# A change to a kernel

A Trainium2 kernel in raw Bass. Each change is traced through the code before it is run; then its result is given, and at the end why.

## The inputs

From the reference program:

~~~python
D_MODEL = 1024
BATCH = 1
SEQ = 256
DEPTH = 1
DEC_BATCH = 8
DEC_SEQ = 8
PAST_LEN = 2048
PAGE_SIZE = 128
N_META = 16
D_MIX = D_MODEL
C_A = D_MIX // 2
HEAD_A = 64
H_A = C_A // HEAD_A
C_B = D_MIX - C_A
CONV_W = 31
D_DECAY_LORA = 64
D_AAA_LORA = 64
D_GATE_LORA = 128
SHIFT_COLS = 3 * C_A + D_DECAY_LORA + D_AAA_LORA + D_GATE_LORA
IN_COLS = SHIFT_COLS + 2 * C_B
N_EXPERTS = 32
TOP_K = 4
D_FF = D_MODEL
SWIGLU_LIMIT = 7.0
SWIGLU_ALPHA = 1.702
MOE_BLOCK = 128
RMS_EPS = 1e-5
LN_EPS = 1e-5
GN_EPS = 64e-5
kernel_name = "rwkv7_conformer_conv_moe_hybrid_step"
~~~

The reference program's inputs, by name, type and shape:

~~~text
x_prompt: float32 [1, 256, 1024]
x_sample: float32 [8, 8, 1024]
state_wkv: float32 [1, 8, 8, 64, 64]
state_shift: float32 [1, 8, 1792]
state_conv: float32 [1, 8, 30, 512]
meta_tokens: float32 [16, 1024]
norm_mix: float32 [1, 1024]
w_in: float32 [1, 1024, 2816]
tshift_mu: float32 [1, 1792]
decay_w0: float32 [1, 512]
decay_w2: float32 [1, 64, 512]
iclr_a0: float32 [1, 512]
iclr_a2: float32 [1, 64, 512]
gate_g2: float32 [1, 128, 512]
k_k: float32 [1, 512]
k_a: float32 [1, 512]
r_k: float32 [1, 8, 64]
lnx_w: float32 [1, 512]
lnx_b: float32 [1, 512]
glu_b: float32 [1, 1024]
dw_weight: float32 [1, 31, 512]
dw_bias: float32 [1, 512]
conv_ln_w: float32 [1, 512]
conv_ln_b: float32 [1, 512]
w_out: float32 [1, 1024, 1024]
norm_ffn: float32 [1, 1024]
w_router: float32 [1, 1024, 32]
b_router: float32 [1, 32]
w_gate: float32 [1, 32, 1024, 1024]
b_gate: float32 [1, 32, 1024]
w_up: float32 [1, 32, 1024, 1024]
b_up: float32 [1, 32, 1024]
w_down: float32 [1, 32, 1024, 1024]
b_down: float32 [1, 32, 1024]
norm_final: float32 [1024]
~~~

## The kernel

This version passes the check below. Parts that the changes do not touch are left out, as marked.

~~~python
from contextlib import ExitStack
import concourse.bass as bass
from concourse import mybir
ALU = mybir.AluOpType
ACT = mybir.ActivationFunctionType
AX = mybir.AxisListType
F32 = mybir.dt.float32
BF16 = mybir.dt.bfloat16
I32 = mybir.dt.int32
U32 = mybir.dt.uint32
P = 128
DM = 1024
# ... lines 13 to 32 left out
UNITS_IN = 11
UNITS_OUT = 4
UPRE = UNITS_IN + UNITS_OUT
C = 64
# ... lines 37 to 44 left out
def build(nc, a):
    ctx = ExitStack()
    with ctx:
# ... lines 48 to 50 left out
        def lsem(name):
            stage_sems.append(nc.alloc_semaphore(name))
            return stage_sems[-1]
# ... lines 54 to 128 left out
        unit_used = sem("unit_used")
# ... lines 130 to 137 left out
        def load_unit(sp, t):
            if 4 <= t < UNITS_IN:
                sp.wait_ge(unit_used, t - 3)
# ... lines 141 to 220 left out
        x_in = [lsem(f"x_in{i}") for i in range(3)]
# ... lines 222 to 230 left out
        R = {n: lsem("mix_" + n) for n in names}
# ... lines 232 to 234 left out
        def wait_block(eng, n):
            if half_of[n]:
                eng.wait_ge(unit_used, unit_of[n] + 1)
# ... lines 238 to 257 left out
        def load_vectors(eng, first, last):
            for k in range(first, last):
# ... lines 260 to 265 left out
        with nc.Block() as block:
            @block.sync
            def _(sp):
# ... lines 269 to 302 left out
                sp.wait_ge(unit_used, 8)
                for t in range(UNITS_IN, UPRE):
# ... lines 305 to 465 left out
            def _(pe):
# ... lines 467 to 491 left out
                def project(n, between={}):
# ... lines 493 to 502 left out
                    for c in range(KC):
                        if n == 0:
                            pe.wait_ge(R["hT_ready"], c + 1)
                        if c in between:
                            between[c]()
                        mm = M.matmul(bank[:, n % 4, 0:NT], w[:, c, b * P:b * P + P], hT[:, c, :],
                                      start=(c == 0), stop=(c == KC - 1))
                    mm.then_inc(unit_used if b else R["proj_first"], 1)
# ... lines 511 to 604 left out
            def _(dve):
# ... lines 606 to 616 left out
                for i, (t0, n) in enumerate(TILES):
                    if i == 1:
                        continue
# ... lines 620 to 790 left out
                for j in range(4):
                    last = V.scalar_tensor_tensor(rkT[:, j, :], rT[:, j, :], vecA[:, V_RK + j:V_RK + j + 1],
# ... lines 793 to 856 left out
        S = {n: lsem("scan_" + n) for n in names}
# ... lines 858 to 1001 left out
        def scan_pe(pe):
# ... lines 1003 to 1126 left out
            def each(b, lhs, rhs, n_out, n_free, first, last, o=0):
                for j in range(NPAIR):
                    for i in range(2):
                        mm = M.matmul(bank1(b, o)[64 * i:64 * i + n_out, j, 0:n_free], lhs(i, j), rhs(i, j),
                                      start=(first and j == 0), stop=(last and j == NPAIR - 1))
                return mm
            def four_ways(b, lhs, rhs, to, first, last):
                for j in range(NPAIR):
                    for i in range(2):
                        mm = M.matmul(bank[side(to(i, j)), b + j % 2, C * (j // 2):C * (j // 2) + C], lhs(i, j), rhs(i, j),
                                      start=(first and j < 2), stop=(last and j >= 2))
# ... lines 1138 to 1157 left out
            def update_z(c, b, first):
                p, q, n, ts = chunk(c)
                return each(b, lambda i, j: KB[c][:, j, i, :], lambda i, j: VU[p][:, i, q, j, :],
                            64, C, first, True)
            def output_y(c, b, first):
                p, q, n, ts = chunk(c)
                return each(b, lambda i, j: VU[p][:, i, q, j, :], lambda i, j: SC[:, c, j, i, 0, 0:n],
                            64, n, first, True)
# ... lines 1166 to 1248 left out
        def scan_dve(dve):
# ... lines 1250 to 1279 left out
            for k in range(2):
                last = V.tensor_tensor(KBH[:, :, k].rearrange("p j (s t) -> p j s t", t=SL),
# ... lines 1282 to 1288 left out
            def products(s, left, right):
                n = 16 // s
                t = at_word(31616, 256)[:, 0:n * s * s * s].rearrange("p (n r c k) -> p n r c k", r=s, c=s, k=s)
                for k in range(s):
                    last = V.tensor_tensor(t[:, :, :, :, k], left[:, :, :, k:k + 1].broadcast_to([P, n, s, s]),
# ... lines 1294 to 1297 left out
            def products8(left, right):
                for m in range(2):
                    last = V.tensor_tensor(t8[:, m], left[:, m].unsqueeze(3).broadcast_to([P, 8, 8, 8]),
# ... lines 1301 to 1321 left out
            first, second = products8(x[:, :, 0:8, 0:8], y[:, :, 0:8, 8:16])
            link(V.scalar_tensor_tensor(invp[:, 0:128].rearrange("p (x c) -> p x c", c=8), first, -1.0, second,
                                        ALU.mult, ALU.subtract))
            first, second = products8(p8, x[:, :, 8:16, 8:16])
            link(V.tensor_tensor(x[:, :, 0:8, 8:16], first.rearrange("p (n r) c -> p n r c", n=2),
                                 second.rearrange("p (n r) c -> p n r c", n=2), ALU.add))
# ... lines 1328 to 1392 left out
        aT = at_word(3584, 4, 2, C)
# ... lines 1394 to 1398 left out
        xg = at_word(5504, 512)
# ... lines 1400 to 1423 left out
        over = [7424]
        def bit(*shape, dt=F32):
            n = 1
            for d in shape:
                n *= d
            v = at_word(over[0], *shape, dt=dt)
            over[0] += (n + 1) // 2 if dt == BF16 else n
            assert over[0] <= 8000
            return v
        logits = bit(3, NE)
        best = bit(3, 8)
        left = bit(3, NE)
        top = bit(3, 8)
        ex = bit(3, NE)
        esum = bit(3)
        erec = bit(3)
        mask = bit(3, NE, dt=BF16)
        cnt, extra, incA, incB, exc = bit(NE), bit(NE), logits[:, 0, :], logits[:, 1, :], logits[:, 2, :]
        eps = small[:, 48:49]
        eps_fin = small[:, 49:50]
        gcol = small[:, 52:53]
        F = {n: lsem("f_" + n) for n in [
            "x_in", "bias_raw", "wr_in", "gffn_in", "gfin_in", "bias_in",
            "ysum_done", "ysum_ready", "ymean_done", "y_centered", "y_squared", "yvar_done", "yroot_ready", "yinv_ready", "ybc_done",
            "y_scaled", "yT_ready", "dstep",
            "zp_done", "zp_ready", "zx_ready", "xy_done", "x2_ready", "xsq_ready", "ssq_done", "lg_done", "lg4_ready", "sq4_ready",
            "acc_turned", "acc_ready", "ms_ready", "rms_ready", "wrg_ready", "ssum_done", "logits_done",
            "rstd_ready", "h_ready", "gat_done", "xg_ready", "bdown_in", "gt_turned", "gt_ready",
            "zp_turned", "zp_copied", "top_ready", "ex_ready", "mask_ready", "rank_done", "tab_ready", "bias_split",
            "p_ready", "pg_ready", "esel_ready", "x_done", "x_ready", "g_done", "u_done",
            "t1_ready", "sg_ready", "act_ready", "a_turned", "aT_ready", "ys_ready", "pgt_done",
            "pgt_ready", "cmb_done", "cmb_read", "mstep", "pstep", "eps_set", "fin_sq", "gcol_ready", "y1_ready", "yr_ready", "y2_ready", "y3_ready",
            "act_half", "a_half_turned", "aT_half", "fin_root", "fin_ready", "over_added"]}
        BIG = 2 * UNIT
        EU, NSLOT, GROUP = 6, 8, 4
        NGROUP = NE // GROUP
        PEEL = 2
        PER = EU * GROUP
        assert NSLOT == RING
        landed = unit_landed
# ... lines 1464 to 1469 stand in the diff
        FREED_BY = [0, 0, 0, 0, 0, UNITS_IN + 2, UNITS_IN + 4, UNITS_IN + 4]
        def counter(it, group=1, r=0):
            def at(m, c):
                return it * (group * m) + (r * m + c)
            return at
        def unit_tile(k):
            s = BIG_SLOT[k % NSLOT]
            v = in_ring(BIG * s, BIG, 1)[:, :, 0] if s < 4 else at_word(EXT_AT[s - 4], BIG)
            return v.rearrange("p (c n) -> p c n", n=DM)
        def unit_src(e, n):
            w = a[("w_gate", "w_up", "w_down")[n // 2]][0][bass.ds(e, 1)]
            return w.rearrange("o (u p q) n -> u p (o q) n", u=2, q=4)[n % 2]
        def start_unit(sp, e, k):
            sp.dma_start(unit_tile(k), unit_src(e, k % EU)).then_inc(landed[k % NSLOT], 16)
        CMB_BANKS = [5, 4, 3, 2, 6, 7]
        LAST_BANKS = [5, 4, 3, 0, 6, 7]
        ROW_TURNS = [(0, 0, 7), (0, 1, 1), (1, 0, 0), (1, 1, 5), (0, 2, 2), (1, 2, 4)]
        def out_rows(cc):
            t = UNITS_IN + OUT_ORDER.index(cc // 2)
            return slot(t, DM)[:, cc % 2, :]
        def project_z(pe, d, first=4, last=8):
            if d == 0 and first == 4:
                pe.wait_ge(S["zT_ready"], 4)
                wait_unit(pe, UNITS_IN)
                wait_unit(pe, UNITS_IN + 1)
            if d >= 2:
                pe.wait_ge(F["zp_ready"], d - 1)
            for cc in range(first, last):
                mm = nc.tensor.matmul(bank[:, (d + 1) % 2, 0:NT], out_rows(cc)[:, P * d:P * d + P], zT[:, cc - 4, :],
                                      start=(cc == 4), stop=(cc == 7))
                if d == KC - 1 and cc == 5:
                    mm.then_inc(unit_used, 1)
            if last == 8:
                mm.then_inc(F["zp_done"], 1)
        def over_blocks(eng, body, after):
            n_over = eng.value_load(blocktab[0:1, NBLK:NBLK + 1], min_val=0, max_val=NOVER)
            with eng.If(n_over > 0):
                with eng.Fori(NE, NE + NOVER) as it:
                    with eng.If(n_over > it - NE):
                        body(it)
                after()
        fin_junk = unit_tile(6).rearrange("p c n -> p (c n)")[:, 0:DM]
        with nc.Block() as block:
            @block.sync
            def _(sp):
                scan_sp(sp)
                sp.wait_ge(S["y5_done"], 1)
                sp.dma_start(flat(xTk), xt_dram).then_inc(F["x_in"], 16)
                sp.wait_ge(S["w_done"], 5)
                sp.dma_start(wr, a["w_router"][0].rearrange("(c p) e -> p c e", c=KC)).then_inc(F["wr_in"], 16)
                sp.dma_start(brow, a["b_router"].broadcast_to([P, NE])).then_inc(F["wr_in"], 16)
                sp.dma_start(gffn2, a["norm_ffn"][0].rearrange("(c p) -> p c", c=KC),
                             allow_slow_non_contiguous=True).then_inc(F["wr_in"], 16)
                for u in range(2):
                    sp.dma_start(gffn.rearrange("p (q h) -> p h q", q=4)[:, u],
                                 a["norm_ffn"][0].rearrange("(u p q) -> u p q", u=2, q=4)[u],
                                 allow_slow_non_contiguous=True).then_inc(F["gffn_in"], 16)
                sp.wait_ge(F["zp_copied"], 1)
                sp.dma_start(a["wkv_prompt"][0, 0].rearrange("(j h) v k -> (h v) j k", h=2), zpT)\
                    .then_inc(out_stored, 16)
                sp.dma_start(gfin, a["norm_final"].rearrange("(o d) -> o d", o=1).broadcast_to([P, DM]))\
                    .then_inc(F["gfin_in"], 16)
                sp.wait_ge(S["y_read"], 5)
                sp.wait_ge(S["s_ready"], 5)
                sp.wait_ge(S["zT_ready"], 4)
                for k in range(NSLOT):
                    if FREED_BY[k]:
                        sp.wait_ge(unit_used, FREED_BY[k])
                    start_unit(sp, k // EU, k)
                w = unit_src(NSLOT // EU, NSLOT % EU)
                sp.wait_ge(F["ssq_done"], 2)
                sp.dma_start(spare, w[:, 0, :]).then_inc(early_landed, 16)
                for c in range(1, 4):
                    sp.wait_ge(first_quarter, c)
                    sp.dma_start(unit_tile(NSLOT)[:, c - 1, :], w[:, c, :])\
                        .then_inc(landed[0] if c == 3 else early_landed, 16)
                w = unit_src((NSLOT + 1) // EU, (NSLOT + 1) % EU)
                for c in range(4):
                    if c < 3:
                        sp.wait_ge(first_quarter, 3 + c + 1)
                    else:
                        sp.wait_ge(unit_used, UPRE + 2)
# ... lines 1552 to 1557 stand in the diff
                    for k in range(PER):
                        sp.wait_ge(unit_used, it * PER + (UPRE + k - NSLOT + 1))
                        start_unit(sp, it * GROUP + k // EU, k)
                for k in range(PER):
                    sp.wait_ge(unit_used, (NGROUP - 1) * PER + (UPRE + k - NSLOT + 1))
                    if k < PER - 3:
                        start_unit(sp, NE - GROUP + k // EU, k)
                    else:
                        w = a["w_up" if k == PER - 3 else "w_down"][0][NE - 1].rearrange("(u p q) n -> u p q n", u=2, q=4)
                        rows = 4 // PIECES[k]
                        for i in range(PIECES[k]):
                            sp.dma_start(unit_tile(k)[:, rows * i:rows * i + rows, :],
                                         w[0 if k == PER - 2 else 1][:, rows * i:rows * i + rows, :])\
                                .then_inc(piece_landed[k][i - 1] if i else landed[k % NSLOT], 16)
                def body(it):
                    e = sp.value_load(blocktab[0:1, bass.ds(it, 1)], min_val=0, max_val=NE - 1)
                    sp.wait_ge(unit_used, it * EU + UPRE)
                    for n in range(EU):
                        start_unit(sp, e, n)
                sp.wait_ge(F["tab_ready"], 1)
                def again():
                    sp.wait_ge(F["fin_ready"], 6)
                over_blocks(sp, body, again)
                for i in range(3):
                    sp.wait_ge(F["fin_ready"], i + 1)
                    if i == 0:
                        sp.dma_start(a["y_prompt"][0, 0:P - META, :], fin[META:P, 0, :]).then_inc(out_stored, 16)
                    elif i == 1:
                        sp.dma_start(a["y_prompt"][0, P - META:2 * P - META, :], fin[:, 1, :])\
                            .then_inc(out_stored, 16)
                    else:
                        sp.dma_start(a["y_sample"].rearrange("s t d -> (s t) d"), fin[META:META + NSA, 2, :])\
                            .then_inc(out_stored, 16)
                sp.wait_ge(out_stored, 16 * (stores[0] + 17 + 4))
            @block.gpsimd
            def _(pool):
                scan_pool(pool)
# ... lines 1595 to 1608 left out
            def _(act):
# ... lines 1610 to 1650 left out
                def take_rows(n):
                    act.wait_ge(F["gat_done"], n)
                    A.copy(xg, bank[:, 5, :]).then_inc(F["xg_ready"], 1)
                act.wait_ge(F["bias_split"], 1)
                act.wait_ge(F["gat_done"], 1)
                A.copy(xg[:, 0:256], bank[:, 1, 0:256]).then_inc(F["xg_ready"], 1)
                act.wait_ge(F["top_ready"], 1)
                A.activation(ex, ex, ACT.Exp).then_inc(F["ex_ready"], 1)
                act.wait_ge(out_stored, 16 * (stores[0] + 17))
                for i, (t0, n) in enumerate(TILES):
                    A.activation(h[0:n, i, :], acc[0:n, i, :], ACT.Identity, scale=small[0:n, 28 + i:29 + i])\
                        .then_inc(F["h_ready"], 1)
                def sigmoid(at):
                    act.wait_ge(F["t1_ready"], at(1, 1))
                    A.activation(sg, t1, ACT.Sigmoid, scale=ALPHA).then_inc(F["sg_ready"], 1)
                def take_act(at):
                    act.wait_ge(F["a_turned"], at(1, 1))
                    A.copy(aT.rearrange("p m h s -> p (m h s)"), bank[:, 4, :]).then_inc(F["aT_ready"], 1)
                def take_down(at, skipped=0):
                    act.wait_ge(F["gcol_ready"], at(1, 1 - skipped))
                    act.wait_ge(unit_used, at(EU, UPRE + EU))
                    A.activation(y1, bank[:, 2, :], ACT.Identity, scale=gcol).then_inc(F["y1_ready"], 1)
                    act.wait_ge(F["yr_ready"], at(1, 1 - skipped))
                    A.copy(y2, yr).then_inc(F["y2_ready"], 1)
                def take_last(at):
                    act.wait_ge(F["a_half_turned"], 1)
                    A.copy(aT[:, 0:2].rearrange("p m h s -> p (m h s)"), bank[:, 0, 0:2 * P]).then_inc(F["aT_half"], 1)
                    act.wait_ge(F["a_turned"], at(1, 1))
                    A.copy(aT[:, 2:4].rearrange("p m h s -> p (m h s)"), bank[:, 1, 2 * P:4 * P])\
                        .then_inc(F["aT_ready"], 1)
                    act.wait_ge(F["pgt_done"], at(1, 1))
                    A.copy(PgT, bank[:, 3, 0:NT]).then_inc(F["pgt_ready"], 1)
                    act.wait_ge(F["eps_set"], 1)
                    A.activation(small[:, 50:51], eps_fin, ACT.Sqrt)
                    act.wait_ge(unit_used, at(EU, UPRE + EU))
                    A.copy(yr, bank[:, 2, :]).then_inc(F["ys_ready"], 1)
                def body(at, first=False, last=False):
                    sigmoid(at)
# ... lines 1689 to 1699 stand in the diff
                    take_rows(at(1, 2))
                    sigmoid(at)
                    take_act(at)
                    take_down(at, skipped=1)
                for r in range(PEEL):
                    body(counter(0, GROUP, r), first=(r == 0))
                with act.Fori(0, NGROUP - 1) as it:
                    for r in range(PEEL, PEEL + GROUP):
                        body(counter(it, GROUP, r))
                for r in range(PEEL, GROUP):
                    body(counter(NGROUP - 1, GROUP, r), last=(r == GROUP - 1))
                def norm(i, rows):
                    n = TILES[i][1]
                    A.activation(fin_junk[0:n, :].rearrange("p (h d) -> p h d", h=2), rows, ACT.Square,
                                 accum_out=small[0:n, 40 + i:41 + i]).then_inc(F["fin_sq"], 1)
                def sums(i):
                    return acc[0:TILES[i][1], i, :].rearrange("p (h d) -> p h d", h=2)
                def root(i, k):
                    n = TILES[i][1]
                    act.wait_ge(F["fin_sq"], k)
                    A.activation(small[0:n, 36 + i:37 + i], small[0:n, 40 + i:41 + i], ACT.Sqrt,
                                 bias=eps_fin[0:n, :], scale=1.0 / DM).then_inc(F["fin_root"], 1)
                for i in range(3):
                    if i < 2:
                        act.wait_ge(F["cmb_read"], 6 * (NE - 2) + 2 * i + 2)
                        norm(i, sums(i))
                    else:
                        act.wait_ge(F["cmb_done"], 6 * (NE - 1))
                        norm(i, bank[0:TILES[i][1], 6:8, :])
                    root(i, i + 1)
                act.wait_ge(F["tab_ready"], 1)
                def again():
                    act.wait_ge(F["over_added"], 1)
                    for i in range(3):
                        norm(i, sums(i))
                        root(i, 4 + i)
# ... lines 1736 to 1740 left out
            def _(pe):
# ... lines 1742 to 1778 left out
                def router(group):
                    for c in range(4 * group, 4 * group + 4):
# ... lines 1781 to 1785 left out
                        if c == 4:
                            mm.then_inc(unit_used, 1)
# ... lines 1788 to 1802 left out
                for d in range(KC):
# ... lines 1804 to 1807 left out
                    for cc in range(4):
                        if d == 0:
                            pe.wait_ge(F["yT_ready"], cc + 1)
                        mm = M.matmul(bank[:, (d + 1) % 4, 0:NT], out_rows(cc)[:, P * d:P * d + P], yT[:, cc, :],
                                      start=(cc == 0), stop=(cc == 3))
                        if (d, cc) in ((0, 0), (KC - 1, 1)):
                            mm.then_inc(unit_used, 1)
                        if cc == 3:
# ... lines 1816 to 1819 left out
                router(1)
                pe.wait_ge(F["lg4_ready"], 1)
                for i, (t0, n) in enumerate(TILES):
                    mm = M.matmul(bank[0:n, 6, NE * i:NE * i + NE], lg4[:, t0:t0 + n], expert_row,
                                  start=True, stop=True)
                mm.then_inc(F["logits_done"], 1)
                pe.wait_ge(F["sq4_ready"], 1)
                for i, (t0, n) in enumerate(TILES):
                    mm = M.matmul(bank[0:n, 6, NE * 3 + i:NE * 3 + i + 1], sq4[:, t0:t0 + n], ones[:, 0:1],
                                  start=True, stop=True)
                mm.then_inc(F["ssum_done"], 1)
                for k in range(2, 6):
                    turn_rows(k)
                def idle_product(n):
                    for hb in range(n):
                        M.matmul(bank[64 * (hb % 2):64 * (hb % 2) + 64, 7, :], ones[:, 0:C], acc[:, 0, 0:512],
                                 start=True, stop=True)
                pe.wait_ge(F["acc_ready"], 3)
                idle_product(1)
                pe.wait_ge(F["mask_ready"], 1)
                for i, (t0, n) in enumerate(TILES):
                    o = bank[:, 3, NE * i:NE * i + NE]
                    for k in range(i):
                        M.matmul(o, onesbf, mask[:, k, :], start=(k == 0), stop=False)
                    M.matmul(o, tribf[0:n, :], mask[0:n, i, :], start=(i == 0), stop=True)
                for i, (t0, n) in enumerate(TILES):
                    mm = M.matmul(bank[:, 3, NE * 3:NE * 4], onesbf[0:n, :], mask[0:n, i, :],
                                  start=(i == 0), stop=(i == 2))
                mm.then_inc(F["rank_done"], 1)
                idle_product(2)
                def gather(rows, sel):
                    for i, (t0, m) in enumerate(TILES):
                        for hb in range(2):
                            mm = M.matmul(bank[64 * hb:64 * hb + 64, 5, :], sel[0:m, i, :],
                                          rows[0:m, i, 512 * hb:512 * hb + 512], start=(i == 0), stop=(i == 2))
                    mm.then_inc(F["gat_done"], 1)
                def turn(src, b, ms=range(4)):
# ... lines 1857 to 1864 stand in the diff
                        if early and k in (NSLOT, NSLOT + 1):
                            pe.wait_ge(early_landed, 96)
                        w = unit_tile(k)
                        for c in range(4):
                            cc = 4 * u + c
                            rows = w[:, c, :]
                            if early and k == NSLOT:
                                rows = w[:, c - 1, :] if c else spare
                            if final and k in PIECES and c and c % (4 // PIECES[k]) == 0:
                                pe.wait_ge(piece_landed[k][c // (4 // PIECES[k]) - 1], 16)
                            if final and w3 == 2 and cc == 2:
# ... lines 1876 to 1882 stand in the diff
                                              rows[:, 512 * hb:512 * hb + 512], start=(cc == 0),
                                              stop=(w3 == 2 and cc == KC - 1))
                        mm.then_inc(unit_used, 1)
                    if w3 == 0:
                        pe.wait_ge(F["esel_ready"], at(1, 1))
                    if w3 < 2:
                        for hb in range(2):
                            mm = M.matmul(bank[64 * hb:64 * hb + 64, b, :], esel[0:3 * NE, :],
                                          bias2[0:3 * NE, w3, 512 * hb:512 * hb + 512], start=False, stop=True)
                    return mm
                def next_rows(at):
                    pe.wait_ge(F["p_ready"], at(1, 3))
                    gather(h, Pm)
                def turn_act(at):
                    pe.wait_ge(F["act_ready"], at(1, 1))
                    turn(sw, 4).then_inc(F["a_turned"], 1)
                def turn_p(at):
                    pe.wait_ge(F["pg_ready"], at(1, 1))
                    for i, (t0, m) in enumerate(TILES):
                        mm = M.transpose(bank[:, 3, i * P:i * P + m], Pg[0:m, i, :, :], ident[0:m, 0:m])
                    mm.then_inc(F["pgt_done"], 1)
                def gate_up(at, over, final=False, first=False, early=False):
                    pe.wait_ge(F["x_ready"], 1 if first else at(1, 2))
                    product(at, 0, 0, lambda cc: xT[:, cc % 4, cc // 4, :], 0, over, first=first,
# ... lines 1907 to 1918 stand in the diff
                        M.matmul(bank[0:m, LAST_BANKS[2 * i + hb], :], PgT[64 * hb:64 * hb + 64, t0:t0 + m],
                                 yr[64 * hb:64 * hb + 64, :], start=False, stop=True).then_inc(F["cmb_done"], 1)
                def bring_sums(i):
                    m = TILES[i][1]
                    for hb in range(2):
                        M.matmul(bank[0:m, LAST_BANKS[2 * i + hb], :], ident[0:m, 0:m],
                                 acc[0:m, i, 512 * hb:512 * hb + 512], start=False, stop=False)
                def combine_under(i):
                    t0, m = TILES[i]
                    for y in (y1, y2, y3):
                        for hb in range(2):
                            M.matmul(bank[0:m, LAST_BANKS[2 * i + hb], :], PT[64 * hb:64 * hb + 64, t0:t0 + m],
                                     y[64 * hb:64 * hb + 64, :], start=(y is y1), stop=False)
                def combine(at, biased=False, skipped=0):
                    pe.wait_ge(F["pgt_ready"], at(1, 1))
                    pe.wait_ge(F["y1_ready"], at(1, 1 - skipped))
# ... lines 1935 to 1941 stand in the diff
                            M.matmul(bank[0:m, bk, :], gT32[NE * g:NE * g + NE, t0:t0 + m], bdown[NE * g:NE * g + NE, :],
                                     start=True, stop=False)
                    for i, (t0, m) in enumerate(TILES):
                        for y in (y1, y2, y3):
                            for hb in range(2):
                                mm = M.matmul(bank[0:m, CMB_BANKS[2 * i + hb], :], PT[64 * hb:64 * hb + 64, t0:t0 + m],
                                              y[64 * hb:64 * hb + 64, :], start=(y is y1 and not biased),
                                              stop=(y is y3))
                                if y is y3:
                                    mm.then_inc(F["cmb_done"], 1)
                def last_body():
                    at = counter(NGROUP - 1, GROUP, GROUP - 1)
                    before = counter(NGROUP - 1, GROUP, GROUP - 2)
                    over = (GROUP - 1, (NGROUP - 1) * (16 * PER // NSLOT))
                    gate_up(at, over, final=True)
                    pe.wait_ge(F["cmb_read"], before(6, 0))
                    pe.wait_ge(F["pgt_ready"], before(1, 1))
                    pe.wait_ge(F["y1_ready"], before(1, 1))
                    pe.wait_ge(F["y2_ready"], before(1, 1))
                    pe.wait_ge(F["y3_ready"], before(1, 1))
                    combine_under(0)
                    pe.wait_ge(F["act_half"], 1)
                    turn(sw, 0, (0, 1)).then_inc(F["a_half_turned"], 1)
                    pe.wait_ge(F["act_ready"], at(1, 1))
                    turn(sw, 1, (2, 3)).then_inc(F["a_turned"], 1)
                    turn_p(at)
                    down(at, over, final=True)
                    pe.wait_ge(F["pgt_ready"], at(1, 1))
                    combine_under(1)
                    pe.wait_ge(F["ys_ready"], 1)
                    add_last(0)
                    add_last(1)
                    combine_under(2)
# ... lines 1975 to 1981 stand in the diff
                    gate_up(at, over, first=first, early=first or second)
# ... lines 1983 to 1989 stand in the diff
                    next_rows(counter(it, GROUP, r + 1))
                    if not first:
                        pe.wait_ge(F["cmb_read"], before(6, 2))
                    turn_act(at)
# ... lines 1994 to 2011 stand in the diff
                    pe.wait_ge(F["cmb_read"], at(6, -6))
                    next_rows(at)
                    pe.wait_ge(F["xg_ready"], at(1, 2))
                    turn(xg, 5).then_inc(F["x_done"], 1)
                    gate_up(at, over)
                    turn_act(at)
                    turn_p(at)
                    down(at, over)
                    combine(at, skipped=1)
                for half in range(2):
                    for i, (t0, m) in enumerate(TILES):
                        if not half:
                            pe.wait_ge(F["acc_ready"], (3, 4, 6)[i])
                            pe.wait_ge(F["p_ready"], i + 1)
                        for hb in range(2):
                            at = 512 * hb + 256 * half
                            mm = M.matmul(bank[64 * hb:64 * hb + 64, 1 + 4 * half, 0:256], Pm0[0:m, i, :],
                                          acc[0:m, i, at:at + 256], start=(i == 0), stop=(i == 2))
                    mm.then_inc(F["gat_done"], 1)
                pe.wait_ge(F["xg_ready"], 2)
                for half in range(2):
                    turn(xg, 7 - 3 * half, (2 * half, 2 * half + 1)).then_inc(F["x_done"], 1)
# ... lines 2034 to 2044 stand in the diff
            @block.vector
            def _(dve):
                scan_dve(dve)
                V = nc.vector
                link = chain(dve, F["dstep"])
                dve.wait_ge(out_stored, 16 * stores[0])
                V.memset(eps, GN_EPS)
                V.memset(eps_fin, RMS_EPS).then_inc(F["eps_set"], 1)
                for j in range(4):
                    dve.wait_ge(F["ymean_done"], j + 1)
                    V.scalar_tensor_tensor(yT[:, j, :], bank[:, 4 + j, 0:NT], -1.0 / HD, yT[:, j, :],
                                           ALU.mult, ALU.add).then_inc(F["y_centered"], 1)
                dve.wait_ge(F["bias_in"], 16 * 12)
                for j in range(4):
                    dve.wait_ge(F["y_centered"], j + 1)
                    V.scalar_tensor_tensor(ycg[:, j, :], yT[:, j, :], vecA[:, V_LW + j:V_LW + j + 1], gT[:, j, :],
                                           ALU.mult, ALU.mult)
                for j in range(4):
                    last = V.scalar_tensor_tensor(bonT[:, j, :], bonT[:, j, :], vecA[:, V_LB + j:V_LB + j + 1],
                                                  gT[:, j, :], ALU.add, ALU.mult)
                link(last)
                dve.wait_ge(F["yroot_ready"], 1)
                V.reciprocal(yrstd, yrstd).then_inc(F["yinv_ready"], 1)
                dve.wait_ge(F["wr_in"], 48)
                V.tensor_tensor(wr, wr, b3(gffn2, NE), ALU.mult).then_inc(F["wrg_ready"], 1)
                dve.wait_ge(F["y_squared"], 4)
                for j in range(5):
                    if j < 4:
                        dve.wait_ge(F["ybc_done"], j + 1)
                        V.tensor_tensor(yT[:, j, :], bank[:, 4 + j, 0:NT], ycg[:, j, :], ALU.mult)\
                            .then_inc(F["y_scaled"], 1)
                    if j:
                        dve.wait_ge(F["y_scaled"], j)
                        V.tensor_tensor(yT[:, j - 1, :], yT[:, j - 1, :], bonT[:, j - 1, :], ALU.add)\
                            .then_inc(F["yT_ready"], 1)
                for d in range(KC):
# ... lines 2081 to 2096 left out
                for i in range(3):
                    last = V.scalar_tensor_tensor(logits[:, i, :], bank[:, 6, NE * i:NE * i + NE],
# ... lines 2099 to 2123 left out
                def take_x(n):
                    dve.wait_ge(F["x_done"], n)
# ... lines 2126 to 2130 left out
                V.tensor_copy(xg[:, 256:512], bank[:, 5, 0:256]).then_inc(F["xg_ready"], 1)
                for half in range(2):
                    dve.wait_ge(F["x_done"], half + 1)
# ... lines 2134 to 2230 left out
                def body(it, r, first=False, last=False):
                    at = counter(it, GROUP, r)
                    e_next = at(1, 1)
                    def rank_next(i, m):
                        return rankm[0:m, i, bass.ds(e_next, 1)]
                    if first:
                        make_esel(0)
                        make_pg(lambda i, m: rankm[0:m, i, 0:1], 0)
                    if last:
                        glu_last(at, at(1, 1))
                        return
                    make_p(rank_next)
                    glu(at, at(1, 1))
                    if not first:
                        add_rows(counter(it, GROUP, r - 1))
                    take_p(at)
                    make_pg(rank_next, e_next)
                    make_esel(e_next)
                    take_x(at(1, 3))
                    split_rows(at)
                def over_body(it):
                    at = counter(it)
                    e = dve.value_load(blocktab[0:1, bass.ds(it, 1)], min_val=0, max_val=NE - 1)
                    dve.wait_ge(F["cmb_read"], at(6, -6))
                    V.tensor_scalar(rk, rankm[:, :, bass.ds(e, 1)], blockbase[:, bass.ds(it, 1)], None, ALU.subtract)\
# ... lines 2256 to 2265 left out
                body(0, 0, first=True)
                make_table()
                for r in range(1, PEEL):
                    body(0, r)
                with dve.Fori(0, NGROUP - 1) as it:
                    for r in range(PEEL, PEEL + GROUP):
                        body(it, r)
                for r in range(PEEL, GROUP):
                    body(NGROUP - 1, r, last=(r == GROUP - 1))
# ... lines 2275 to 2328 left out
~~~

## The check

Each version is built for the chip and then run in the instruction-level simulator with its race detector on. The run must end, and the outputs must be finite and agree with the reference within bounds. A version can fail by a data race, a semaphore race, a deadlock, NaN or inf, wrong values, a read of memory that it has not written, or a refusal by the build. The simulator fills memory that was never written with NaN and refuses most reads of bytes that still belong to an earlier tile.

## Change 1, to the kernel above

~~~diff
--- before.py
+++ after.py
@@ -1464,6 +1464,7 @@
         landed_before = [16 * sum(slot_no(t) == i for t in range(UNITS_IN + UNITS_OUT)) for i in range(NSLOT)]
         first_quarter = lsem("first_quarter")
         early_landed = lsem("early_landed")
+        first_half = lsem("first_half")
         PIECES = {PER - 3: 4, PER - 2: 2, PER - 1: 4}
         piece_landed = {k: [lsem(f"piece_landed{k}_{i}") for i in range(1, n)] for k, n in PIECES.items()}
         BIG_SLOT = [0, 1, 4, 5, 6, 2, 3, 7]
@@ -1552,6 +1553,13 @@
                     sp.dma_start(unit_tile(NSLOT + 1)[:, c, :], w[:, c, :])\
                         .then_inc(landed[1] if c == 3 else early_landed, 16)
                 for k in range(NSLOT + 2, PER):
+                    if k == NSLOT + 4:
+                        w = unit_src(k // EU, k % EU)
+                        sp.wait_ge(first_half, 1)
+                        sp.dma_start(unit_tile(k)[:, 0:2, :], w[:, 0:2, :]).then_inc(early_landed, 16)
+                        sp.wait_ge(unit_used, UPRE + k - NSLOT + 1)
+                        sp.dma_start(unit_tile(k)[:, 2:4, :], w[:, 2:4, :]).then_inc(landed[k % NSLOT], 16)
+                        continue
                     sp.wait_ge(unit_used, UPRE + k - NSLOT + 1)
                     start_unit(sp, k // EU, k)
                 with sp.Fori(1, NGROUP - 1) as it:
@@ -1689,11 +1697,14 @@
                     if last:
                         take_last(at)
                         return
-                    take_rows(at(1, 3))
-                    take_act(at)
                     if first:
+                        take_act(at)
+                        take_rows(at(1, 3))
                         act.wait_ge(F["gt_turned"], 1)
                         A.copy(gT32, bank[:, 6, 0:NT]).then_inc(F["gt_ready"], 1)
+                    else:
+                        take_rows(at(1, 3))
+                        take_act(at)
                     take_down(at)
                 def over_body(it):
                     at = counter(it)
@@ -1857,8 +1868,10 @@
                     for m in ms:
                         mm = M.transpose(bank[:, b, m * P:m * P + P], src.rearrange("t (p q) -> t q p", q=4)[:, m, :], ident)
                     return mm
-                def product(at, k0, b, tokens, w3, over, final=False, first=False, early=False):
+                def product(at, k0, b, tokens, w3, over, final=False, first=False, early=False, between=None):
                     for u in range(2):
+                        if u and between:
+                            between()
                         k = EU * over[0] + k0 + u
                         rounds = 16 * (k // NSLOT + 1)
                         pe.wait_ge(landed[k % NSLOT], over[1] + (landed_before[k % NSLOT] + rounds))
@@ -1876,7 +1889,9 @@
                                 pe.wait_ge(F["aT_ready"], at(1, 1))
                             if early and k < 2 and c:
                                 mm.then_inc(first_quarter, 1)
-                            if first and cc == 2:
+                            if first and k == 4 and c == 2:
+                                mm.then_inc(first_half, 1)
+                            if first and w3 == 0 and cc == 2:
                                 pe.wait_ge(F["x_ready"], 2)
                             for hb in range(2):
                                 mm = M.matmul(bank[64 * hb:64 * hb + 64, b, :], tokens(cc),
@@ -1907,12 +1922,12 @@
                             early=early).then_inc(F["g_done"], 1)
                     product(at, 2, 1, lambda cc: xT[:, cc % 4, cc // 4, :], 1, over, final,
                             early=early).then_inc(F["u_done"], 1)
-                def down(at, over, final=False):
+                def down(at, over, final=False, first=False, between=None):
                     if final:
                         pe.wait_ge(F["aT_half"], 1)
                     else:
                         pe.wait_ge(F["aT_ready"], at(1, 1))
-                    product(at, 4, 2, lambda cc: aT[:, cc % 4, cc // 4, :], 2, over, final)
+                    product(at, 4, 2, lambda cc: aT[:, cc % 4, cc // 4, :], 2, over, final, first=first, between=between)
                 def add_last(i):
                     t0, m = TILES[i]
                     for hb in range(2):
@@ -1935,7 +1950,6 @@
                     pe.wait_ge(F["y2_ready"], at(1, 1 - skipped))
                     pe.wait_ge(F["y3_ready"], at(1, 1 - skipped))
                     if biased:
-                        pe.wait_ge(F["gt_ready"], 1)
                         pe.wait_ge(F["bdown_in"], 16 * 4)
                         for k, bk in enumerate(CMB_BANKS):
                             g, (t0, m) = k % 4, TILES[k // 2]
@@ -1975,7 +1989,7 @@
                     pe.wait_ge(F["cmb_read"], 6 * (NE - 2))
                     bring_sums(2)
                     add_last(2)
-                def body(it, r, first=False, second=False):
+                def body(it, r, first=False, second=False, late=False):
                     at = counter(it, GROUP, r)
                     before = counter(it, GROUP, r - 1)
                     over = (r, it * (16 * PER // NSLOT))
@@ -1983,7 +1997,9 @@
                     if not first:
                         if not second:
                             pe.wait_ge(F["cmb_read"], before(6, 0))
-                        combine(before, biased=second)
+                        if second:
+                            pe.wait_ge(F["gt_ready"], 1)
+                        combine(before, biased=late)
                         pe.wait_ge(F["cmb_read"], before(6, 1))
                     if first:
                         pe.wait_ge(F["h_ready"], 3)
@@ -1994,18 +2010,21 @@
                     if not first:
                         pe.wait_ge(F["cmb_read"], before(6, 3))
                     turn_p(at)
-                    pe.wait_ge(F["xg_ready"], at(1, 3))
-                    turn(xg, 5).then_inc(F["x_done"], 1)
+                    def turn_next():
+                        pe.wait_ge(F["xg_ready"], at(1, 3))
+                        turn(xg, 5).then_inc(F["x_done"], 1)
                     if first:
+                        down(at, over, first=True, between=turn_next)
                         for k in range(6):
                             g, i = k % 4, k // 2
                             t0, m = TILES[i]
                             mm = M.matmul(bank[NE * g:NE * g + NE, 6, t0:t0 + m], gates[0:m, i, :], ident[0:m, 0:m],
                                           start=True, stop=True)
                         mm.then_inc(F["gt_turned"], 1)
-                    if not first:
+                    else:
+                        turn_next()
                         pe.wait_ge(F["cmb_read"], before(6, 4))
-                    down(at, over)
+                        down(at, over)
                 def over_body(it):
                     at = counter(it)
                     over = (0, it * 16 + 16 * (PER * NGROUP // NSLOT - NE))
@@ -2034,11 +2053,12 @@
                 pe.wait_ge(F["bias_in"], 16 * 12)
                 for r in range(PEEL):
                     body(0, r, first=(r == 0), second=(r == 1))
+                pe.wait_ge(early_landed, 112)
                 with pe.Fori(0, NGROUP - 1) as it:
                     for r in range(PEEL, PEEL + GROUP):
                         body(it, r)
                 for r in range(PEEL, GROUP - 1):
-                    body(NGROUP - 1, r)
+                    body(NGROUP - 1, r, late=True)
                 last_body()
                 pe.wait_ge(F["tab_ready"], 1)
                 over_blocks(pe, over_body, lambda: None)
~~~

### Trace

1. The diff, hunk by hunk.
- Hunk 1 allocates `first_half`.
- Hunk 2 (SP): unit k=12 (`NSLOT + 4`) is loaded in two halves. Rows c=0,1 go out after `first_half` and increment `early_landed`. Rows c=2,3 go out after `unit_used` and increment `landed[4]`.
- Hunk 3 (ACT): in the first body `take_act` (bank 4) comes before `take_rows` (bank 5, xg).
- Hunk 4 (PE): `product` gains `between`, called before u=1.
- Hunk 5: `first_half` is incremented at k=4, c=2; the `x_ready` 2 wait is restricted to `w3 == 0`.
- Hunk 6: `down` passes `first` and `between`.
- Hunk 7: the `gt_ready` wait leaves `combine`.
- Hunks 8 and 9: `body` gains `late`; `second` waits for `gt_ready`; bias is applied when `late`.
- Hunk 10: in the first body the xg turn (bank 5) moves inside `down` (bank 2), and the gates turn (bank 6) follows `down`.
- Hunk 11: PE waits `early_landed` 112 after the peeled bodies; the bodies `range(PEEL, GROUP - 1)` of the last group get `late=True`.

2. Early overwrite of unit 4. Does the half load hit rows that are still read? `unit_tile(12)` takes `BIG_SLOT[12 % 8]`, the tile of k=4. At u=0 of the first `down`, k = 0+4+0 = 4. At c=2, before its matmuls, `mm.then_inc(first_half, 1)` attaches to the last matmul of c=1. The Trainium skill's TensorE page says that MATMULs complete in program order, so rows c=0,1 have been read by then. The second half waits `unit_used >= UPRE + 5`, the completion of unit 4. The data regions are safe. `mm` exists, since c=0 and c=1 have assigned it.

3. Counts on `landed[4]`. Unit 12 formerly gave 16 by `start_unit`; now its second half gives 16. The totals for later units are unchanged. PE's wait for k=12 on `landed[4]` covers rows 2,3. Rows 0,1 are counted in `early_landed` 112, waited before the Fori, whose first body has r=2 and k=12. The reader of the first half is therefore covered.

4. `early_landed` by hand. The spare load gives 16. Unit 8 has c=1,2 on `early_landed` (32) and c=3 on `landed[0]`. Unit 9 has c=0,1,2 (48) and c=3 on `landed[1]`. The total is 96, which is why the old `pe.wait_ge(early_landed, 96)` at k=8 and k=9 meant that all six had landed. There is now a seventh increment, to 112. Can it be in flight while PE waits for 96?

5. Order of the seventh load against that wait. PE program order is body 0: `gate_up` (k=0..3), `next_rows`, `turn_act`, `turn_p`, `down` (k=4, where `first_half` rises, then k=5). Body 1 follows: `gate_up` with k=6, 7, then 8 and 9, which carry the 96 waits. The increment that releases the seventh DMA thus precedes both waits on PE. SP needs `unit_used` UPRE+3 for unit 10 and UPRE+4 for unit 11, both met by k=2 and k=3 of body 0, and then `first_half` 1. Nothing on SP requires PE to have passed a 96 wait. The seventh DMA can be issued during `down` of body 0, a whole half body before PE reaches k=8.

6. Are the first six known to have landed when the seventh is issued? SP waits `first_quarter` and `unit_used` between them, which are releases of the destination tiles, not completions of those loads. No printed SP wait names `early_landed`, `landed[0]` or `landed[1]`. PE's waits in body 0 are for units 0 to 5; the k=4 wait is `landed[4]` of the earlier unit. None of these implies completion of the six. Queue order does not help: the skill's DMA page says completion is not FIFO per issuing engine, and that two in-flight DMAs sharing one semaphore can satisfy a threshold before the older has fully landed. Six loads partly done, say at 90, plus 6 engine completions of the seventh, make 96. PE then passes at k=8 with part of unit 9 not landed. The 96 wait can be met by different increments. This is a semaphore race.

7. Does the preceding `landed` wait rescue it? At k=8 PE waits `landed[0]`, which covers c=3 of unit 8; at k=9, `landed[1]` covers c=3 of unit 9. At the k=8 wait, `landed[0]` does not cover unit 9's three pieces on `early_landed`. The race stays open.

8. Reordering in body 0: is there a cycle? ACT waits `a_turned` 1 and copies aT; PE's `turn_act` has run after `next_rows`. PE's `down` waits `aT_ready`, does u=0, then `turn_next` waits `xg_ready` 3, which ACT gives after `gat_done` 3, already signalled by `next_rows`. PE then finishes k=5 and turns the gates; ACT waits `gt_turned`, copies, and enters `take_down`. SP's wait on `first_half` depends only on k=4, loaded long before. No cycle appears.

9. Banks: `turn(xg, 5)` sits between bank 2 matmuls of the open group; bank 5 is another bank, so the bank 2 bits survive. It overwrites bank 5 after `xg_ready` 3, once ACT has read it. The gates turn writes bank 6, read by ACT after `gt_turned`; body 1's `combine` writes bank 6 only after `gt_ready` 1. That closes.

10. `x_ready` restriction: `first` reached only `product` with w3=0 before; `down` now passes it with w3=2, and the added `w3 == 0` keeps the wait where it was. Nothing changes.

11. Late bias: `range(PEEL, GROUP - 1)` is r=2 alone, so bias is added once, to expert NE-3's combination. `gt_ready` was waited in body 1 and `bdown_in` is waited in `combine`. Start flags follow `biased`. Whether gT32 and bdown keep their bytes until then depends on allocations in left-out lines; no printed write touches them.

12. Weighing: slots, banks and the bias count hold. The fault is the seventh increment on `early_landed`, released before PE's waits for 96 and not ordered after the first six completions. The detector should meet it at the k=8 wait in body 1, as a semaphore race, before any value can be judged. Simulated timing would probably give right numbers, but the ordering is missing on every schedule. The forecast is a failure by semaphore race.

Verdict before the run: it fails with a semaphore race (chance of passing: 10 in 100).

### Result

The version failed with a semaphore race.

~~~text
SemaphoreRace: PE (I-3138) waits for semaphore $243 early_landed >= 96, which can be met by SP (I-1355) (incremented it to 64), SP (I-1357) (incremented it to 80), SP (I-1359) (incremented it to 96) and also by SP (I-1357) (incremented it to 80), SP (I-1359) (incremented it to 96), SP (I-1367) (incremented it to 112): on hardware the wait may pass after either.
~~~

## Trying a fix

Step 6 found this. I-3138 is PE's `early_landed` wait for 96; I-1359 supplies the sixth increment, I-1367 the seventh, to 112. A repair can order I-1367 after the six; an SP wait does so without another semaphore.

~~~diff
--- before.py
+++ after.py
@@ -1557,4 +1557,5 @@
                         w = unit_src(k // EU, k % EU)
                         sp.wait_ge(first_half, 1)
+                        sp.wait_ge(early_landed, 96)
                         sp.dma_start(unit_tile(k)[:, 0:2, :], w[:, 0:2, :]).then_inc(early_landed, 16)
                         sp.wait_ge(unit_used, UPRE + k - NSLOT + 1)
~~~

SP issues the seventh load only after 96 has been reached, so its increment follows all six that PE's wait counts. The six are already issued and need nothing further from SP, so no cycle arises; totals stay at 112. The remaining risk is a hidden second fault, most likely the bytes of `gT32` or `bdown` being reused before the late bias, since their placement is left out. Chance of passing: 84 in 100.

The patched version passed the check.

The pass confirms that the seventh increment was the fault and bears out the forecast, in the simulator; it was not run on a chip. The patch cures the race but adds more order than the data needs: SP holds the seventh load, and every load behind it, until the six have landed, so they cannot overlap. A semaphore of its own for that piece, waited by PE at 16 in place of 112, would keep the overlap.

## Why change 1 failed

The rule is on the Trainium skill's DMA page: completion is not FIFO per issuing engine, and in-flight DMAs that share a semaphore can fill a count together. Before the change, the threshold of 96 was the full total of `early_landed`, so no increment existed that could stand in for one of the six. With the seventh increment in flight, a count of 96 alone no longer shows that all six pieces have landed (not run on a chip).

An increment beyond a wait's count is safe when it is ordered after the wait, or after the increments that the wait counted; it races only when it is ordered after neither. SP's own wait before issuing the load supplies that order.

The trace in hindsight. The forecast before the run was right. Steps 4 to 6 decided it. Recounted: 16 + 32 + 48 = 96; units 10 and 11 need UPRE+3 and UPRE+4; `range(PEEL, GROUP - 1)` is r=2 alone, and that body's `combine(before, ...)` is for expert NE-3. The patched version keeps the reordered xg turn, the late bias and the split load, and it passed with them, so the check found no fault in what steps 8, 9 and 11 weighed; no run tested those hunks alone. Step 11 rested partly on left-out allocations.

To carry over. When a DMA is added to a semaphore that an existing wait reads at its full total, check whether the new DMA can be issued before the earlier loads are known to have landed; if so, the old threshold no longer shows that they have.
